# A change to a kernel

A Trainium2 kernel in raw Bass. Each change is traced through the code before it is run; then its result is given, and at the end why.

## The inputs

From the reference program:

~~~python
D_MODEL = 1024
BATCH = 1
SEQ = 128
DEPTH = 2
DEC_BATCH = 1
DEC_SEQ = 256
PAST_LEN = 128
GRID_W = 64
N_EVEN = (DEPTH + 1) // 2
N_ODD = DEPTH // 2
CHUNK = 128
Q_BLOCK = 128
RET_HEADS = 4
RET_DK = 128
RET_DV = 128
ML_HEADS = 4
ML_DK = 128
ML_DV = 128
GQA_HEADS = 8
GQA_KV_HEADS = 2
GQA_HD = 64
DIFF_HEADS = 4
DIFF_DH = 64
ROPE_THETA = 10000.0
PEER_HEADS = 8
N_KEYS = 128
N_EXPERTS = N_KEYS * N_KEYS
PK_DIM = 256
PK_TOPK = 16
PEER_BLOCK = 128
N_MOD = 6
ALPHA = (2 * DEPTH) ** 0.25
BETA = (8 * DEPTH) ** -0.25
LN_EPS = 1e-5
RMS_EPS = 1e-6
EVEN_WIDTHS = (RET_HEADS * RET_DK, RET_HEADS * RET_DK, RET_HEADS * RET_DV, RET_HEADS * RET_DV,
               ML_HEADS * ML_DK, ML_HEADS * ML_DK, ML_HEADS * ML_DV, ML_HEADS * ML_DV, 4 * ML_HEADS)
EVEN_IN = sum(EVEN_WIDTHS)
EVEN_MIX = RET_HEADS * RET_DV + ML_HEADS * ML_DV
ODD_IN = sum(ODD_WIDTHS)
ODD_MIX = GQA_HEADS * GQA_HD + DIFF_HEADS * 2 * DIFF_DH
~~~

The reference program's inputs, by name, type and shape:

~~~text
x_prompt: float32 [1, 128, 1024]
x_sample: float32 [1, 256, 1024]
state_ret: float32 [1, 1, 2, 4, 128, 128]
state_mlstm_C: float32 [1, 1, 2, 4, 128, 128]
state_mlstm_n: float32 [1, 1, 2, 4, 128]
state_mlstm_m: float32 [1, 1, 2, 4]
cache_gqa_k: float32 [1, 1, 128, 2, 64]
cache_gqa_v: float32 [1, 1, 128, 2, 64]
cache_diff_k: float32 [1, 1, 128, 4, 2, 64]
cache_diff_v: float32 [1, 1, 128, 4, 128]
c: float32 [1, 1024]
c_ctx: float32 [1024]
ada_w: float32 [2, 1024, 6144]
ada_b: float32 [2, 6144]
ln_g: float32 [2, 2, 1024]
ln_b: float32 [2, 2, 1024]
even_w_in: float32 [1, 1024, 4112]
even_b_gate: float32 [1, 16]
ret_decay_logit: float32 [1, 2, 4]
ret_gn_g: float32 [1, 512]
ml_gn_g: float32 [1, 512]
even_w_out: float32 [1, 1024, 1024]
odd_w_in: float32 [1, 1024, 2304]
q_norm_g: float32 [1, 64]
k_norm_g: float32 [1, 64]
diff_lambda: float32 [1, 4, 64]
diff_subln_g: float32 [1, 128]
odd_w_out: float32 [1, 1024, 1024]
peer_w_q: float32 [2, 1024, 2048]
peer_sub_keys: float32 [2, 2, 128, 128]
peer_u: float32 [2, 16384, 1024]
peer_v: float32 [2, 16384, 1024]
~~~

## The kernel

This version passes the check below. Parts that the changes do not touch are left out, as marked.

~~~python
from contextlib import ExitStack
import math
import numpy as np
import concourse.bass as bass
from concourse import mybir
from concourse.alu_op_type import AluOpType as ALU
F32 = mybir.dt.float32
F32R = mybir.dt.float32r
BF16 = mybir.dt.bfloat16
U32 = mybir.dt.uint32
ACT = mybir.ActivationFunctionType
AX = mybir.AxisListType.X
P = 128
D = 1024
KB = D // P
TT = 3
T = TT * P
# ... lines 18 to 26 left out
CH = 512
# ... lines 28 to 31 left out
TG = 32
# ... lines 33 to 37 left out
COND = (0, 1, 1)
# ... lines 39 to 46 left out
        self.eng, self.sem, self.n = eng, sem, 0
    def mark(self, ins):
        self.n += 1
        ins.then_inc(self.sem, 1)
    def wait(self):
        self.eng.wait_ge(self.sem, self.n)
    def seq(self, ins):
        self.mark(ins)
        self.wait()
def build(nc, I, O):
# ... lines 57 to 66 left out
    def sb(st, name, shape, dt=F32):
        return st.enter_context(nc.sbuf_tensor(unique(name), shape, dt))
    def ps(st, name, shape, dt=F32):
        return st.enter_context(nc.psum_tensor(unique(name), shape, dt))
    def sem(st, name):
        s = nc.alloc_semaphore(unique(name))
        taken_sems.append(s)
        return s
    with top:
        X = sb(top, "X", [P, TT, D])
# ... lines 77 to 82 left out
        FOLD = sb(top, "ln_fold", [P, 2, KB, 2])
        ROOM = -(-nc.sbuf_base // 32) * 32
        WD = nc.dram_tensor("spread_gates", [P, T // TG, N_KEYS, TG], F32).ap()
        ident = CST[:, C_IDENT:C_IDENT + P]
# ... lines 87 to 129 left out
                def _(sp):
                    sp.dma_start(CT[:, :, :], I["cond_t"]).then_inc(small_in, 16)
                    for m in range(FIRST):
                        if m >= SLOTS:
                            sp.wait_ge(w_used, m - SLOTS + 1)
                        sp.dma_start(W[:, m % SLOTS], ada_half(0, m)).then_inc(w_in[m % SLOTS], 16)
# ... lines 136 to 187 left out
        def transpose_modulate(HT, l, first, split=None, ahead=(), COLS=None, gate=True):
# ... lines 189 to 194 left out
                    sem(st, n) for n in ("turned", "act_took", "dve_took", "gate_done", "gate_cols_ready", "gate_took"))
# ... lines 196 to 200 left out
                def _(sp):
                    load_ahead(sp, ahead)
                @block.tensor
                def _(pe):
                    for kb in range(KB):
                        if kb >= 4:
                            pe.wait_ge(act_took if kb % 2 == 0 else dve_took, kb // 2 - 1)
                        for t in range(TT):
                            mm = pe.transpose(PT[:, kb % 4, t * P:(t + 1) * P], X[:, t, kb * P:(kb + 1) * P], ident)
                        mm.then_inc(turned, 1)
                    if gate:
                        pe.wait_ge(cols, 1)
                    for c in range(2 if gate else 0):
                        for kb in range(KB):
                            mm = pe.matmul(PG[:, c, kb // 4, (kb % 4) * P:(kb % 4 + 1) * P], COLS[:, kb, c, :], ident,
                                           start=True, stop=True)
                    if gate:
                        mm.then_inc(gate_done, 1)
                @block.gpsimd
                def _(pool):
                    if gate:
                        m = MOD[:, l, (first + 2) * KB:(first + 3) * KB, :]
                        pool.tensor_copy(COLS[:, :, :, :], m.unsqueeze(3).broadcast_to([P, KB, 2, P])).then_inc(cols, 1)
                @block.scalar
                def _(act):
                    for kb in range(0, KB, 2):
                        act.wait_ge(turned, kb + 1)
                        act.activation(HT[:, kb, 0:P], PT[:, kb % 4, 0:P], ACT.Identity, scale=mod(first + 1, kb, 0),
                                       bias=mod(first, kb, 0))
                        act.activation(HT[:, kb, P:T], PT[:, kb % 4, P:T], ACT.Identity, scale=mod(first + 1, kb, 1),
                                       bias=mod(first, kb, 1)).then_inc(act_took, 1)
                    if gate:
                        act.wait_ge(gate_done, 1)
                    for c in range(2 if gate else 0):
                        act.activation(GATE[:, c, :], PG[:, c].rearrange("p a n -> p (a n)"), ACT.Copy).then_inc(gate_took, 1)
# ... lines 236 to 289 left out
                def _(sp):
                    for n in range(NCH):
                        if n >= 2:
                            sp.wait_ge(aw_used, n - 1)
                        sp.dma_start(AW[:, n % 2], ada_half(0, FIRST + n)).then_inc(aw_in[n % 2], 16)
                        if n + SLOTS < NCH:
                            sp.wait_ge(w_lo, n + 1)
                            sp.dma_start(W[:, n % SLOTS], I["even_w"][n + SLOTS]).then_inc(w_in[n % SLOTS], 16)
                @block.gpsimd
                def _(pool):
                    pool.memset(GW[:, :, :], 0.0).then_inc(zeroed, 1)
                    pool.memset(GB[:, :], 0.0).then_inc(zeroed, 1)
                    pool.memset(MVA[:, :, :, P:P + 1], 1.0).then_inc(ones_done, 1)
                    pool.wait_ge(zeroed, 2)
                    for kind, at in enumerate((0, 64, 32, 96)):
                        pool.dma_start(GW[:, :, at:at + H], I["even_w_gate"][kind]).then_inc(gate_in, 16)
                        pool.dma_start(GB[at:at + H, :], I["even_b_gate"][kind]).then_inc(gate_in, 16)
                    pool.wait_ge(ones_done, 1)
                    pool.wait_ge(gate_mod, 1)
                    pool.tensor_copy(COLS[:, :, :, :], MOD[:, 0, 2 * KB:3 * KB, :].unsqueeze(3).broadcast_to([P, KB, 2, P])).then_inc(cols_made, 1)
# ... lines 310 to 418 left out
                    def low_part(n):
                        dve.wait_ge(w_hi, n + 1)
                        dve.tensor_tensor(WL[:, n % PARTS], W[:, n % SLOTS], WH[:, n % PARTS].bitcast(F32), ALU.subtract).then_inc(w_lo, 1)
# ... lines 422 to 455 left out
        def retention(QKT, RV, MIX, RT):
            DT, QD, KD, CD = RT
            with ExitStack() as st:
                S0 = sb(st, "state0", [P, 2, H, P])
                SU = sb(st, "state1", [P, 2, H, P])
                NS = sb(st, "prompt_state", [P, 2, H, P])
                AT = sb(st, "att_t", [P, 2, TT, P])
                QF = sb(st, "q_decayed", [P, 2, 2, 2, P])
                KR = sb(st, "k_decayed", [P, 2, 4, P])
                PA = ps(st, "att_ps", [P, 2, CH])
                PK = ps(st, "k_rows_ps", [P, 2, CH])
                PS = ps(st, "state_ps", [P, 2, CH])
# ... lines 468 to 474 left out
                def _(sp):
                    sp.dma_start(S0[:, :, :, :], I["state_ret"]).then_inc(s_in, 16)
                    sp.wait_ge(st_taken, H)
                    sp.dma_start(O["new_ret"], NS[:, :, :, :]).then_inc(out_st, 16)
                    sp.wait_ge(out_st, 16)
# ... lines 480 to 535 left out
                def _(dve):
                    def begin(h):
# ... lines 538 to 542 left out
                        for d in range(2):
                            ins = dve.tensor_tensor(QF[:, h % 2, d, :, :], QKT[:, h, P:T].rearrange("p (t l) -> p t l", t=2),
# ... lines 545 to 549 left out
                    for h in range(H):
                        dve.wait_ge(st_done, h + 1)
                        dve.tensor_copy(NS[:, :, h, :], PS[:, h % 2, 0:2 * P].rearrange("p (d e) -> p d e", d=2))
                        for d in range(2):
                            ins = dve.scalar_tensor_tensor(SU[:, d, h, :], S0[:, d, h, :], CD[:, d * H + h:d * H + h + 1],
# ... lines 555 to 565 left out
        def norm_tile(dve, v, f, t, S, root_in, root_out, scaled):
# ... lines 567 to 573 left out
            dve.tensor_scalar_add(S[2][:, t, 2:3], S[2][:, t, 1:2], LN_EPS).then_inc(root_in, 1)
            dve.wait_ge(root_out, t + 1)
            v.seq(dve.reciprocal(S[2][:, t, 2:3], S[2][:, t, 2:3]))
            dve.tensor_scalar(S[2][:, t, 3:4], S[2][:, t, 0:1], S[2][:, t, 2:3], -1.0, ALU.mult, ALU.mult).then_inc(scaled, 1)
            dve.wait_ge(scaled, t + 1)
        def norm_apply(act, t, S, root_in, root_out, scaled, normed):
# ... lines 580 to 602 stand in the diff
        def restore_x(pool, LN, row_in, step, done):
            pool.wait_ge(row_in, 32)
            for t in range(TT):
                pool.tensor_tensor(X[:, t, :], X[:, t, :], LN[:, 0, :], ALU.mult).then_inc(step, 1)
                pool.wait_ge(step, t + 1)
                pool.tensor_tensor(X[:, t, :], X[:, t, :], LN[:, 1, :], ALU.add).then_inc(done, 1)
# ... lines 609 to 611 left out
        def out_project(MIX, MT, W, w_in, l, HH, HL, ahead, behind, RG=None):
            with ExitStack() as st:
                S = norm_tiles(st)
                HT = sb(st, "next_ht", [P, TT, KB, P])
# ... lines 616 to 619 left out
                PF = ps(st, "f_ps", [P, TT, 2, CH])
                PT = ps(st, "mix_t_ps", [P, 2, CH])
                normed, x_turned, x_taken, scaled = (sem(st, n) for n in ("normed", "x_turned", "x_taken", "scaled"))
# ... lines 623 to 627 left out
                def _(sp):
                    load_ahead(sp, ahead)
                    if RG is None:
                        sp.wait_ge(turned, 2 * TT)
                    else:
                        sp.wait_ge(mix_ready, TT)
                    load_ahead(sp, behind)
                @block.tensor
                def _(pe):
                    for t in range(TT):
                        if RG is not None:
                            pe.wait_ge(mix_ready, t + 1)
                        for half in range(2):
# ... lines 641 to 643 left out
                            for k in range(4):
                                mm = pe.transpose(PT[:, n % 2, k * P:(k + 1) * P], MIX[:, t, 4 * half + k, :], ident)
                            mm.then_inc(turned, 1)
                        pe.wait_ge(taken, 2 * t + 2)
                        pe.wait_ge(w_in, 32)
                        for n in range(2):
# ... lines 650 to 658 stand in the diff
                        act.dma_start(GN[:, :], spread(I["gn_g"], 2 * HW)).then_inc(row_in, 16)
                    for n in range(2 * TT):
                        t, half = divmod(n, 2)
                        if half == 0 and RG is not None:
                            act.wait_ge(hr_in, t + 1)
                            r = HR[:, t * 2 * H:(t + 1) * 2 * H]
                            act.activation(r, r, ACT.Sqrt).then_inc(hr_out, 1)
# ... lines 666 to 675 stand in the diff
                    fold_norm(dve, v, l, 3, 2 * l)
                    for t in range(TT if RG is not None else 0):
                        a, b = t * 2 * H, (t + 1) * 2 * H
                        for h in range(2 * H):
                            v.mark(dve.bn_stats(HS[:, a + h, :], MIX[:, t, h, :]))
                        v.wait()
# ... lines 682 to 687 left out
                        for h in range(2 * H):
                            m = MIX[:, t, h, :]
                            v.mark(dve.tensor_scalar(m, m, HM[:, a + h, 0:1], HR[:, a + h:a + h + 1], ALU.subtract, ALU.mult))
                        v.wait()
                        dve.wait_ge(row_in, 16)
                        m = MIX[:, t, :, :].rearrange("p h e -> p (h e)")
                        v.seq(dve.tensor_tensor(m, m, GN[:, :], ALU.mult))
                        dve.tensor_tensor(m[:, 0:HW], m[:, 0:HW], RG[:, t, :], ALU.mult).then_inc(mix_ready, 1)
# ... lines 696 to 703 stand in the diff
            def at(self, name, offset, shape, dt=F32):
# ... lines 705 to 714 stand in the diff
            if n >= 2:
                pe.wait_ge(g_done, n - 1)
            b = n % 2
            for k in range(KB):
                for part, (u, x) in enumerate(((UH, HH), (UH, HL), (UL, HH))):
# ... lines 720 to 722 left out
        def peer_front(l, M, shared, ada):
            (HH, HL, U, UH, UL, HG, V0, W0, PH_, HD, u_in, uh, ul, h_done, g_done, v0_in, w0_in, WQ, KEY, wq_in, key_in) = shared
            with ExitStack() as st:
# ... lines 726 to 728 left out
                for name, shape, dt in (("q_t", [P, 2, T], F32), ("scores", [P, 2, TT, N_KEYS], F32), ("scores_rest", [P, TT, N_KEYS], F32),
# ... lines 730 to 740 left out
                    if name == "is_digit":
                        LN = M.at("ln_rows", o, [P, 2, D])
# ... lines 743 to 771 left out
                PS = ps(early, "score_ps", [P, CH])
                if ada is not None:
                    PIECES, HALVES, SLOTS = 4 * ADA_CH, 2 * ADA_CH, 4
# ... lines 775 to 792 left out
                def _(sp):
# ... lines 794 to 802 left out
                    def store(g):
                        sp.wait_ge(w_taken, 8 * g + 8)
                        sp.dma_start(WD[:, g].rearrange("p j t -> p (j t)"), WS[:, g % 2].rearrange("p j t -> p (j t)")).then_inc(w_out[g % 2], 16)
# ... lines 806 to 810 left out
                    gates_at = SEL_N + sum(TAIL_N)
                    for n in range(EARLY):
# ... lines 813 to 818 left out
                        if ada is not None and n < SEL_N:
                            for m in range(3 * n + SLOTS, min(3 * n + SLOTS + 3, PIECES)):
                                sp.wait_ge(aw_used, m - SLOTS + 1)
                                sp.dma_start(AW[:, m % SLOTS], ada_piece(m)).then_inc(aw_in[m % SLOTS], 16)
                        if n == gates_at + 5:
# ... lines 824 to 832 stand in the diff
                    sp.dma_start(W0, WD[:, :, EARLY:EARLY + JC, :].rearrange("p g j t -> p g (j t)")).then_inc(w0_in, 16)
                    spill(EARLY // 4 - 1)
                    for s in range(2):
                        sp.wait_ge(hg_out[s], 16 * (EARLY // 8))
                @block.gpsimd
                def _(pool):
                    restore_x(pool, LN, ln_in, x_step, x_back)
                    if ada is not None:
                        pool.wait_ge(aw_used, PIECES)
                    pool.tensor_copy(COLS[:, :, :, :], MOD[:, l, 5 * KB:6 * KB, :].unsqueeze(3).broadcast_to([P, KB, 2, P])).then_inc(cols_made, 1)
                    pool.wait_ge(cols_made, 1)
                @block.tensor
                def _(pe):
# ... lines 846 to 879 left out
                    def hidden(n):
                        hidden_products(pe, PH_, UH, UL, HH, HL, n, uh, ul, g_done, h_done)
# ... lines 882 to 930 left out
                    for t, few in enumerate(TAIL_N):
# ... lines 932 to 934 left out
                        if t < TT:
                            if t == 0:
                                pe.wait_ge(s_taken, SEL_N)
                            if t == 0 and ada is not None:
                                pe.wait_ge(mod_made, 1)
                            picks(t)
                    for h in range(GATE_N):
# ... lines 942 to 949 stand in the diff
                @block.scalar
                def _(act):
# ... lines 952 to 970 left out
                    def gelu(n):
                        act.wait_ge(h_done, n + 1)
                        m, j = divmod(n, 4)
                        if j == 0 and m >= 2:
                            act.wait_ge(hg_out[m % 2], 16 * (m // 2))
                        act.activation(HG[:, m % 2, j, :], PH_[:, n % 2, 0:T], ACT.Gelu_apprx_tanh).then_inc(g_done, 1)
                        high_part(n + 2)
# ... lines 978 to 1021 left out
                    for h in range(GATE_N):
                        for q in range(4 * h, 4 * h + 4):
                            spread_rows(q)
                        if h < 4:
# ... lines 1026 to 1033 stand in the diff
                @block.vector
                def _(dve):
                    v = Steps(dve, v_step)
                    def query_low(b):
                        dve.wait_ge(qh, b + 1)
                        dve.tensor_tensor(WQL[:, b % 2], WQ[:, b // 2 % 2, :, b % 2 * P:b % 2 * P + P], WQH[:, b % 2].bitcast(F32),
                                          ALU.subtract).then_inc(ql, 1)
                    def low_part(n):
                        dve.wait_ge(uh, n + 1)
                        dve.tensor_tensor(UL[:, n % 2, :], U[n // JC % 2][:, n % JC, :], UH[:, n % 2, :].bitcast(F32),
                                          ALU.subtract).then_inc(ul, 1)
# ... lines 1045 to 1097 left out
                    def key_sums(t, c):
                        ins = dve.tensor_reduce(GS[:, t, 1 + c, :], EQ[:, :, :], AX, ALU.add)
# ... lines 1100 to 1125 left out
                    def one_hots(h):
# ... lines 1127 to 1133 left out
                        v.mark(dve.tensor_tensor(pairs(RM[:, :, :]), each(I2), keys, ALU.is_equal))
                        dve.tensor_tensor(pairs(L[:, h % 2]), each(I1), keys, ALU.is_equal)
                        v.wait()
                        for part, g in enumerate((G1, G2, G3)):
# ... lines 1138 to 1148 stand in the diff
                    for b in range(SEL_N):
                        low_part(b + 1)
                        if b + 2 < SEL_N:
                            query_low(b + 2)
# ... lines 1153 to 1161 left out
                    low_part(n + 2)
                    softmax_in()
                    digits()
                    low_part(n + 3)
# ... lines 1166 to 1176 stand in the diff
                        for c in range(2):
                            key_numbers(t, c)
# ... lines 1179 to 1185 stand in the diff
                    low_part(n + 1)
                    split_gate(0)
                    low_part(n + 2)
                    split_gate(1)
                    low_part(n + 3)
# ... lines 1191 to 1193 left out
                    assert n == SEL_N + sum(TAIL_N) + 1
                    one_hots(0)
                    for h in range(GATE_N):
                        if n < EARLY + 2:
                            low_part(n)
# ... lines 1199 to 1204 stand in the diff
        def peer_experts(l, M, shared, out, behind, next_h):
            (HH, HL, U, UH, UL, HG, V0, W0, PH_, HD, u_in, uh, ul, h_done, g_done, v0_in, w0_in, WQ, KEY, wq_in, key_in) = shared
            with ExitStack() as st:
                V1 = M.at("v_slot1", M.phase + 6144, [P, JC, D])
                W1 = M.at("w_ring1", M.phase + 22528, [P, T // TG, JC * TG])
# ... lines 1210 to 1212 left out
                LN = M.at("ln_rows", M.phase + 57344, [P, 2, D])
                S = (M.at("ln_tmp", M.phase + 65536, [P, D]), M.at("ln_stats", M.phase + 69632, [P, 2, 6]),
                     M.at("ln_moments", M.phase + 69696, [P, TT, 4]))
                LATE = N_KEYS - JC
                VHX, VLX = (M.at(n, o, [P, JC, D], F32R) for n, o in (("v_hi_late", M.u), ("v_lo_late", M.u + 16384)))
                AHX, ALX = (M.at(n, o, [P, JC, T], F32R) for n, o in (("act_hi_late", 0), ("act_lo_late", M.u + 32768)))
                HT = M.at("next_ht", M.phase + 6144, [P, TT, KB, P])
                NHH, NHL = next_h if out is None else (None, None)
                V, W = (V0, V1), (W0, W1)
# ... lines 1222 to 1228 stand in the diff
                block = st.enter_context(nc.Block())
                CHUNKS = N_KEYS // JC
                ORDER = [*range(EARLY // JC, CHUNKS), *range(EARLY // JC)]
# ... lines 1232 to 1235 left out
                def _(sp):
# ... lines 1237 to 1256 left out
                    for m in range(2, CHUNKS):
# ... lines 1258 to 1261 left out
                        if 2 <= ORDER[m] < EARLY // JC:
                            load_hidden(ORDER[m])
                    if out is None:
                        sp.wait_ge(vl, LATE)
                        load_ahead(sp, behind)
# ... lines 1267 to 1276 stand in the diff
                        hidden_products(pe, PH_, UH, UL, HH, HL, n, uh, ul, g_done, h_done)
                    def outs(o, t):
                        ah, al, vh_, vl_ = (x[:, o % 2] for x in (AH, AL, VH, VL)) if o < LATE else (x[:, o - LATE] for x in (AHX, ALX, VHX, VLX))
# ... lines 1280 to 1293 left out
                    for t in range(TT):
                        for o in range(LATE, N_KEYS):
                            if t == 0:
# ... lines 1297 to 1305 stand in the diff
                        if n % JC == 0:
                            act.wait_ge(u_in[n // JC % 2], 16 * (n // (2 * JC) + 1))
                        act.activation(UH[:, n % 2, :], U[n // JC % 2][:, n % JC, :], ACT.Copy).then_inc(uh, 1)
# ... lines 1309 to 1316 left out
                    for o in range(N_KEYS):
                        n = BLOCKS[o]
                        if n >= EARLY:
                            act.wait_ge(h_done, n + 1)
                            if n >= EARLY + 2:
                                act.wait_ge(a_made, PLACE[n - 2] + 1)
                            act.activation(G[:, n % 2, :], PH_[:, n % 2, 0:T], ACT.Gelu_apprx_tanh).then_inc(g_done, 1)
                            if n + 2 < N_KEYS:
# ... lines 1325 to 1334 stand in the diff
                    def low_part(n):
                        dve.wait_ge(uh, n + 1)
                        dve.tensor_tensor(UL[:, n % 2, :], U[n // JC % 2][:, n % JC, :], UH[:, n % 2, :].bitcast(F32),
                                          ALU.subtract).then_inc(ul, 1)
# ... lines 1339 to 1363 left out
                    for o in range(N_KEYS):
                        weigh(o)
                        if BLOCKS[o] >= EARLY and BLOCKS[o] + 2 < N_KEYS:
                            low_part(BLOCKS[o] + 2)
                        if o + 1 < N_KEYS:
                            v_part(o + 1)
                    if out is None:
                        fold_norm(dve, v, l + 1, 0, 2 * l + 1)
# ... lines 1372 to 1388 stand in the diff
            M.wq = M.phase + 32768
            st = ExitStack()
            HG = M.at("hidden_ring", 0, [P, 2, 4, T])
            HH = M.at("h_hi", 12288, [P, KB, T], F32R)
            HL = M.at("h_lo", 24576, [P, KB, T], F32R)
            U = tuple(M.at(f"u_slot{n}", M.u + 16384 * n, [P, JC, KB * P]) for n in range(2))
            WQ = M.at("peer_wq", M.wq, [P, 2, KB, 256])
            KEY = M.at("keys_t", M.wq + 16384, [P, 2, N_KEYS])
# ... lines 1397 to 1403 left out
        def peer(l, buffers, out=None, behind=(), next_h=None):
            with ExitStack() as st:
                M, HH, HL, U, HG, WQ, KEY, u_in, wq_in, key_in = buffers[:10]
# ... lines 1407 to 1411 left out
                HD = nc.dram_tensor(unique("hidden_early"), [P, EARLY // 4, 4, T], F32).ap()
                uh, ul, h_done, g_done, v0_in, w0_in = (sem(st, n) for n in (
                    "uh_ready", "ul_ready", "h_done", "g_done", "v_in0", "w_in0"))
                PH_ = ps(st, "hidden_ps", [P, 2, CH])
# ... lines 1416 to 1418 left out
        def odd_project(HH, HL, W, w_in, Z, GS, LN, COLS):
            with ExitStack() as st:
                SLOTS, PARTS, NW = len(w_in), 2, W[0].shape[-1]
                NCH = Z.shape[-1] // NW
                QK_CH, ROPE_CH = -(-(GQ_HEADS + KV_HEADS) * HD // NW), -(-ROPE_HEADS * HD // NW)
                WH, WL = (sb(st, n, [P, PARTS, KB, NW], F32R) for n in ("odd_w_hi", "odd_w_lo"))
# ... lines 1425 to 1431 left out
                ln_in, x_step, x_back, cols_made, gate_rows, gate_taken = (sem(st, n) for n in (
                    "ln_rows_in", "x_step", "x_restored", "gate_cols_made", "gate_rows", "gate_taken"))
                w_hi, w_lo = sem(st, "w_hi_ready"), sem(st, "w_lo_ready")
                g_in, done, taken, v_step, root_in, root_out, rows_ready, out_st = (
                    sem(st, n) for n in ("gain_in", "proj_done", "proj_taken", "v_step", "root_in", "root_out", "rows_ready", "rows_out"))
                block = st.enter_context(nc.Block())
                @block.sync
                def _(sp):
# ... lines 1440 to 1446 stand in the diff
                    sp.dma_start(O["new_gk"], Z[:, 0, 512:640]).then_inc(out_st, 16)
                    sp.dma_start(O["new_dk"], Z[:, 0, 1152:1664]).then_inc(out_st, 16)
                    sp.dma_start(O["new_gv"], Z[:, 0, 1664:1792]).then_inc(out_st, 16)
                    sp.dma_start(O["new_dv"], Z[:, 0, 1792:2304]).then_inc(out_st, 16)
                    sp.wait_ge(out_st, 64)
                @block.gpsimd
                def _(pool):
                    pool.tensor_copy(COLS[:, :, :, :], MOD[:, 1, 2 * KB:3 * KB, :].unsqueeze(3).broadcast_to([P, KB, 2, P])).then_inc(cols_made, 1)
                    restore_x(pool, LN, ln_in, x_step, x_back)
                    pool.wait_ge(cols_made, 1)
                @block.tensor
                def _(pe):
                    for n in range(NCH):
                        if n == 2:
                            pe.wait_ge(cols_made, 1)
                            for c in range(2):
                                for kb in range(KB):
# ... lines 1464 to 1477 stand in the diff
                            mm.then_inc(done, 1)
                @block.scalar
                def _(act):
                    def high_part(n):
# ... lines 1482 to 1488 stand in the diff
                        if n + 1 < NCH:
                            high_part(n + 1)
                        for t in range(TT):
                            item = n * TT + t
                            act.wait_ge(done, item + 1)
                            act.activation(Z[:, t, n * NW:(n + 1) * NW], PJ[:, item % 4, 0:NW], ACT.Copy).then_inc(taken, 1)
                        if n == 3:
                            act.wait_ge(gate_rows, 1)
                            for c in range(2):
                                act.activation(GATE[:, c, :], PG[:, c].rearrange("p a n -> p (a n)"), ACT.Copy).then_inc(gate_taken, 1)
                        if n == QK_CH:
                            act.wait_ge(root_in, 1)
                            act.activation(MS[:, :, :], MS[:, :, :], ACT.Sqrt).then_inc(root_out, 1)
# ... lines 1502 to 1509 stand in the diff
                            z = Z[:, t, 0:NN * HD].rearrange("p (h e) -> p h e", h=NN)
                            v.seq(dve.tensor_tensor(SQ[:, :, :], z, z, ALU.mult))
                            v.seq(dve.tensor_reduce(MS[:, t, :], SQ[:, :, :], AX, ALU.add))
                        dve.tensor_scalar(MS[:, :, :], MS[:, :, :], 1.0 / HD, RMS_EPS, ALU.mult, ALU.add).then_inc(root_in, 1)
# ... lines 1514 to 1523 left out
                    def rotate():
                        dve.wait_ge(taken, TT * ROPE_CH)
                        for t in range(TT):
# ... lines 1527 to 1538 left out
                            for g in range(2):
                                ins = dve.tensor_copy(GS[:, t, g * HD:(g + 1) * HD], Z[:, t, 512 + (1 - g) * HD:512 + (2 - g) * HD])
# ... lines 1541 to 1555 left out
        def attend(Z, GS, MIX, ahead):
            with ExitStack() as st:
# ... lines 1558 to 1561 left out
                E = sb(st, "exp_s", [P, 2, 2, 3 * P])
                ET = sb(st, "exp_t", [P, 2, 2, 3 * P])
                MX = sb(st, "row_max", [P, 2, 2])
                SB = 4
                SU = sb(st, "row_sum", [P, SB, 2])
# ... lines 1567 to 1572 left out
                PS = ps(st, "score_ps", [P, 2, 2, CH])
# ... lines 1574 to 1590 left out
                def _(sp):
                    sp.dma_start(CK[:, 0, :], I["cache_gk"]).then_inc(c_in, 16)
                    for g in range(2):
                        sp.dma_start(CK[:, 1, g * HD:(g + 1) * HD], I["cache_gk"][:, (1 - g) * HD:(2 - g) * HD]).then_inc(c_in, 16)
                    sp.dma_start(CK[:, 2:6, :].rearrange("p b n -> p (b n)"), I["cache_dk"]).then_inc(c_in, 16)
                    sp.dma_start(CV[:, 0:P], I["cache_gv"]).then_inc(c_in, 16)
                    sp.dma_start(CV[:, P:5 * P], I["cache_dv"]).then_inc(c_in, 16)
                    sp.dma_start(LB[:, :], spread(I["diff_lambda"], 4 * HD)).then_inc(l_in, 16)
                    sp.dma_start(SG[:, :], spread(I["diff_subln_g"], P)).then_inc(l_in, 16)
                    load_ahead(sp, ahead)
# ... lines 1601 to 1734 left out
        def mlstm(QKT, MVA, MO, LI, FF, MIX, ahead):
            with ExitStack() as st:
                R = 64
                C0 = sb(st, "mstate0", [P, 2, H, P + 1])
                CU = sb(st, "mstate1", [P, 2, H, P + 1])
# ... lines 1740 to 1773 left out
                def _(sp):
                    sp.dma_start(C0[:, :, :, :], I["state_mlstm"]).then_inc(s_in, 16)
                    sp.wait_ge(zeroed, 1)
                    for d in range(2):
                        sp.dma_start(M0[32 * d:32 * d + H, :], I["state_m"][d]).then_inc(m_in, 16)
                    load_ahead(sp, ahead)
                    sp.wait_ge(m_ready, 1)
                    sp.dma_start(O["new_m"][0], NM[0:H, P - 1:P]).then_inc(out_st, 16)
                    sp.dma_start(O["new_m"][1], NM[32:32 + H, 0:1]).then_inc(out_st, 16)
                    sp.wait_ge(cu_taken, H)
                    sp.dma_start(O["new_mlstm"], NC[:, :, :, :]).then_inc(out_st, 16)
                    sp.wait_ge(out_st, 48)
                @block.gpsimd
                def _(pool):
                    pool.memset(M0[:, :], 0.0).then_inc(zeroed, 1)
                    pool.memset(ONE[:, :], 1.0).then_inc(zeroed, 1)
                    pool.memset(MM[:, :], 0.0).then_inc(zeroed, 1)
                    pool.memset(BB[:, :], 0.0).then_inc(zeroed, 1)
                    pool.memset(SM[:, :, :], 0.0).then_inc(zeroed, 1)
# ... lines 1793 to 1970 left out
            HT = sb(ev, "HT", [P, KB, T])
# ... lines 1972 to 2002 left out
            HT = sb(od, "HT", [P, KB, T])
# ... lines 2004 to 2039 left out
        at = pos[t * P:(t + 1) * P]
# ... lines 2041 to 2111 left out
~~~

## The check

Each version is built for the chip and then run in the instruction-level simulator with its race detector on. The run must end, and the outputs must be finite and agree with the reference within bounds. A version can fail by a data race, a semaphore race, a deadlock, NaN or inf, wrong values, a read of memory that it has not written, or a refusal by the build. The simulator fills memory that was never written with NaN and refuses most reads of bytes that still belong to an earlier tile.

## Change 1, to the kernel above

~~~diff
--- before.py
+++ after.py
@@ -580,23 +580,30 @@
             act.wait_ge(root_in, t + 1)
             act.activation(S[2][:, t, 2:3], S[2][:, t, 2:3], ACT.Sqrt).then_inc(root_out, 1)
             act.wait_ge(scaled, t + 1)
-            act.activation(X[:, t, :], X[:, t, :], ACT.Identity, scale=S[2][:, t, 2:3], bias=S[2][:, t, 3:4]).then_inc(normed, 1)
-        def turn_tile(pe, PT, t, normed, taken, turned):
-            pe.wait_ge(normed, t + 1)
-            if t:
-                pe.wait_ge(taken, t)
-            for kb in range(KB):
-                mm = pe.transpose(PT[:, kb // 4, kb % 4 * P:(kb % 4 + 1) * P], X[:, t, kb * P:(kb + 1) * P], ident)
-            mm.then_inc(turned, 1)
-        def fold_tile(act, PT, HT, t, turned, taken):
+            for half in range(2):
+                x = X[:, t, half * CH:(half + 1) * CH]
+                act.activation(x, x, ACT.Identity, scale=S[2][:, t, 2:3], bias=S[2][:, t, 3:4]).then_inc(normed, 1)
+        def turn_tile(pe, PO, t, normed, turned):
+            for half in range(2):
+                pe.wait_ge(normed, 2 * t + half + 1)
+                for kb in range(4):
+                    at = (4 * half + kb) * P
+                    mm = pe.transpose(PO[:, t, half, kb * P:(kb + 1) * P], X[:, t, at:at + P], ident)
+                mm.then_inc(turned, 1)
+        def fold_tile(act, PO, HT, t, turned, taken):
             c = COND[t]
-            act.wait_ge(turned, t + 1)
-            for kb in range(KB):
-                ins = act.activation(HT[:, t, kb, :], PT[:, kb // 4, kb % 4 * P:(kb % 4 + 1) * P], ACT.Identity,
+            act.wait_ge(turned, 2 * t + 1)
+            for kb in range(4):
+                ins = act.activation(HT[:, t, kb, :], PO[:, t, 0, kb * P:(kb + 1) * P], ACT.Identity,
                                      scale=FOLD[:, 0, kb, c:c + 1], bias=FOLD[:, 1, kb, c:c + 1])
             ins.then_inc(taken, 1)
-        def split_tile(dve, v, HT, HH, HL, t, taken):
-            at = slice(t * P, (t + 1) * P)
+        def split_tile(dve, v, PO, HT, HH, HL, t, turned, taken):
+            at, c = slice(t * P, (t + 1) * P), COND[t]
+            dve.wait_ge(turned, 2 * t + 2)
+            for kb in range(4, KB):
+                v.mark(dve.tensor_scalar(HT[:, t, kb, :], PO[:, t, 1, (kb - 4) * P:(kb - 3) * P], FOLD[:, 0, kb, c:c + 1],
+                                         FOLD[:, 1, kb, c:c + 1], ALU.mult, ALU.add))
+            v.wait()
             dve.wait_ge(taken, t + 1)
             v.seq(dve.tensor_copy(HH[:, :, at], HT[:, t, :, :]))
             v.seq(dve.tensor_tensor(HL[:, :, at], HT[:, t, :, :], HH[:, :, at].bitcast(F32), ALU.subtract))
@@ -650,9 +657,11 @@
                             for k in range(KB):
                                 mm = pe.matmul(PF[:, t, n, :], MT[:, k, t * P:(t + 1) * P], W[:, n, k, :],
                                                start=(k == 0), stop=(k == KB - 1))
+                            if t == TT - 1 and n == 0:
+                                turn_tile(pe, PF, 0, normed, x_turned)
                         mm.then_inc(f_done, 1)
-                    for t in range(TT):
-                        turn_tile(pe, PT, t, normed, x_taken, x_turned)
+                    for t in range(1, TT):
+                        turn_tile(pe, PF, t, normed, x_turned)
                 @block.scalar
                 def _(act):
                     if RG is not None:
@@ -666,10 +675,12 @@
                         act.wait_ge(turned, n + 1)
                         act.activation(MT[:, 4 * half:4 * half + 4, t * P:(t + 1) * P],
                                        PT[:, n % 2, :].rearrange("p (k l) -> p k l", k=4), ACT.Copy).then_inc(taken, 1)
-                    for t in range(TT):
+                    for t in range(TT - 1):
                         norm_apply(act, t, S, root_in, root_out, scaled, normed)
-                    for t in range(TT):
-                        fold_tile(act, PT, HT, t, x_turned, x_taken)
+                    for t in range(TT - 1):
+                        fold_tile(act, PF, HT, t, x_turned, x_taken)
+                    norm_apply(act, TT - 1, S, root_in, root_out, scaled, normed)
+                    fold_tile(act, PF, HT, TT - 1, x_turned, x_taken)
                 @block.vector
                 def _(dve):
                     v = Steps(dve, v_step)
@@ -696,8 +707,10 @@
                     for t in range(TT):
                         dve.wait_ge(f_done, t + 1)
                         norm_tile(dve, v, PF[:, t].rearrange("p a n -> p (a n)"), t, S, root_in, root_out, scaled)
-                    for t in range(TT):
-                        split_tile(dve, v, HT, HH, HL, t, x_taken)
+                        if t == 1:
+                            split_tile(dve, v, PF, HT, HH, HL, 0, x_turned, x_taken)
+                    for t in range(1, TT):
+                        split_tile(dve, v, PF, HT, HH, HL, t, x_turned, x_taken)
         class Map:
             def __init__(self, base, size):
                 self.base, self.size = base, size
@@ -705,10 +718,11 @@
                 n = math.prod(shape[1:]) * (2 if dt == BF16 else 4)
                 assert offset % 32 == 0 and offset + n <= self.size, (name, offset, n, self.size)
                 return nc.alloc_sbuf_tensor_at(unique(name), shape, dt, offset=self.base + offset)[(slice(None),) * len(shape)]
-        EARLY = 64
+        EARLY = 72
         SEL_N = 2 * PH
-        TAIL_N, GATE_N, LAST_N = (9, 3, 3, 4), T // 16, 5
-        assert SEL_N + sum(TAIL_N) + GATE_N + LAST_N == EARLY
+        TAIL_N, GATE_N, LAST_N = (11, 4, 4, 4), T // 16, 5
+        IN_TURN = [2 if h % 6 == 2 else 1 for h in range(GATE_N)]
+        assert SEL_N + sum(TAIL_N) + sum(IN_TURN) + LAST_N == EARLY
         def hidden_products(pe, PH_, UH, UL, HH, HL, n, uh, ul, g_done, h_done):
             pe.wait_ge(uh, n + 1)
             pe.wait_ge(ul, n + 1)
@@ -824,9 +838,9 @@
                             sp.wait_ge(v_gate, TT)
                             sp.wait_ge(gate_rows, 4)
                             sp.dma_start(V0.rearrange("p j n -> p (j n)"), I["peer_v"][l, EARLY // JC].rearrange("p j d -> p (j d)")).then_inc(v0_in, 16)
-                        g, odd = divmod(n - gates_at, 2)
-                        if odd and 0 <= g < T // TG:
-                            store(g)
+                        for g in range(T // TG):
+                            if n == gates_at + sum(IN_TURN[:2 * g + 2]) - 1:
+                                store(g)
                     for g in range(2):
                         sp.wait_ge(w_out[g], 16 * (T // TG // 2))
                     sp.wait_ge(w_done, T // 4)
@@ -942,8 +956,9 @@
                         gates(h)
                         if h < 4:
                             gate_row(h)
-                        hidden(n)
-                        n += 1
+                        for _ in range(IN_TURN[h]):
+                            hidden(n)
+                            n += 1
                     for _ in range(LAST_N):
                         hidden(n)
                         n += 1
@@ -1026,8 +1041,9 @@
                             c, half = divmod(h, 2)
                             act.wait_ge(gate_rows, h + 1)
                             act.activation(GATE[:, c, half * CH:(half + 1) * CH], PT[:, :], ACT.Copy).then_inc(gate_taken, 1)
-                        gelu(n)
-                        n += 1
+                        for _ in range(IN_TURN[h]):
+                            gelu(n)
+                            n += 1
                     for _ in range(LAST_N):
                         gelu(n)
                         n += 1
@@ -1138,11 +1154,11 @@
                             ins = dve.tensor_tensor(pairs(R[:, h % 2, part]), pairs(RM[:, :, :]), each(g), ALU.mult)
                         ins.then_inc(lr_ready, 1)
                         dve.wait_ge(lr_ready, h + 1)
+                    query_low(0)
                     if ada is not None:
                         for n in range(2):
                             dve.memset(PR[:, n, :], 0.0).then_inc(rows_zero, 1)
                         dve.tensor_reduce(PICK[:, :], ident.rearrange("p (j c) -> p c j", j=4), AX, ALU.add).then_inc(pick_made, 1)
-                    query_low(0)
                     query_low(1)
                     low_part(0)
                     v.mark(dve.tensor_copy(IO[:, :], iota[:, 0:TOPK]))
@@ -1166,11 +1182,14 @@
                     v.seq(dve.tensor_copy(IB[:, :, :, :], IX[:, :, :, :]))
                     digit_pairs()
                     low_part(n + 4)
+                    n += 2
                     if ada is not None:
                         dve.wait_ge(mod_turned, HALVES)
                         mod_add(dve, v, ada, PM, 0, N_MOD)
                         dve.sem_inc(mod_made, 1)
+                    low_part(n + 3)
                     softmax_out()
+                    low_part(n + 4)
                     v.mark(dve.tensor_copy(IOB[:, :], iota))
                     n += 5
                     for t in range(TT):
@@ -1179,7 +1198,7 @@
                             low_part(n)
                             n += 1
                             key_sums(t, c)
-                            if c == 0:
+                            if c == 0 or t:
                                 low_part(n)
                                 n += 1
                     low_part(n)
@@ -1199,6 +1218,9 @@
                             n += 1
                         if h + 1 < GATE_N:
                             one_hots(h + 1)
+                        if IN_TURN[h] == 2:
+                            low_part(n)
+                            n += 1
                     while n < EARLY + 2:
                         low_part(n)
                         n += 1
@@ -1222,7 +1244,7 @@
                 PO = ps(st, "out_ps", [P, TT, 2, CH])
                 v_in, w_in = (v0_in, sem(st, "v_in1")), (w0_in, sem(st, "w_in1"))
                 hg_in = [sem(st, f"hidden_in{n}") for n in range(2)]
-                x_ready = sem(st, "x_ready")
+                x_ready, x_step, x_last = sem(st, "x_ready"), sem(st, "x_step"), sem(st, "x_last")
                 (row_in, v_step, vh, vl, a_made, a_done, o_done, root_in, root_out, x_out, f_done, scaled, normed, x_turned, x_taken) = (
                     sem(st, n) for n in ("row_in", "v_step", "vh_ready", "vl_ready", "a_made", "a_done", "o_done", "root_in", "root_out",
                                          "x_out", "f_done", "scaled", "normed", "x_turned", "x_taken"))
@@ -1267,10 +1289,14 @@
                     else:
                         sp.dma_start(LN[:, 0, :], spread(I["ln_g"][l, 1:2, :], D)).then_inc(row_in, 16)
                         sp.dma_start(LN[:, 1, :], spread(I["ln_b"][l, 1:2, :], D)).then_inc(row_in, 16)
-                        for t in range(TT):
+                        for t in range(TT - 1):
                             sp.wait_ge(x_ready, t + 1)
                             sp.dma_start(out[t], X[:, t, :]).then_inc(x_out, 16)
-                        sp.wait_ge(x_out, 16 * TT)
+                        for half in range(2):
+                            c = slice(half * CH, (half + 1) * CH)
+                            sp.wait_ge(x_last, half + 1)
+                            sp.dma_start(out[TT - 1][:, c], X[:, TT - 1, c]).then_inc(x_out, 16)
+                        sp.wait_ge(x_out, 16 * (TT + 1))
                 @block.tensor
                 def _(pe):
                     def hidden(n):
@@ -1297,9 +1323,11 @@
                                 pe.wait_ge(a_done, o + 1)
                                 pe.wait_ge(vl, o + 1)
                             mm = outs(o, t)
+                            if t == TT - 1 and o == LATE + 2 and out is None:
+                                turn_tile(pe, PO, 0, normed, x_turned)
                         mm.then_inc(f_done, 1)
-                    for t in range(TT if out is None else 0):
-                        turn_tile(pe, PH_, t, normed, x_taken, x_turned)
+                    for t in range(1, TT if out is None else 0):
+                        turn_tile(pe, PO, t, normed, x_turned)
                 @block.scalar
                 def _(act):
                     def high_part(n):
@@ -1325,10 +1353,27 @@
                                 high_part(n + 2)
                         if o + 1 < N_KEYS:
                             v_part(o + 1)
-                    for t in range(TT):
-                        norm_apply(act, t, S, root_in, root_out, scaled, normed)
-                    for t in range(TT if out is None else 0):
-                        fold_tile(act, PH_, HT, t, x_turned, x_taken)
+                    norm_apply(act, 0, S, root_in, root_out, scaled, normed)
+                    norm_apply(act, 1, S, root_in, root_out, scaled, normed)
+                    if out is None:
+                        fold_tile(act, PO, HT, 0, x_turned, x_taken)
+                        norm_apply(act, 2, S, root_in, root_out, scaled, normed)
+                        fold_tile(act, PO, HT, 1, x_turned, x_taken)
+                        fold_tile(act, PO, HT, 2, x_turned, x_taken)
+                    else:
+                        act.wait_ge(root_in, TT)
+                        act.activation(S[2][:, 2, 2:3], S[2][:, 2, 2:3], ACT.Sqrt).then_inc(root_out, 1)
+                @block.gpsimd
+                def _(pool):
+                    if out is not None:
+                        pool.wait_ge(row_in, 32)
+                        for t in range(TT - 1):
+                            x = X[:, t, :]
+                            pool.wait_ge(normed, 2 * t + 2)
+                            pool.tensor_tensor(x, x, LN[:, 0, :], ALU.mult).then_inc(x_step, 1)
+                            pool.wait_ge(x_step, t + 1)
+                            pool.tensor_tensor(x, x, LN[:, 1, :], ALU.add).then_inc(x_ready, 1)
+                        pool.wait_ge(x_ready, TT - 1)
                 @block.vector
                 def _(dve):
                     v = Steps(dve, v_step)
@@ -1372,17 +1417,16 @@
                     for t in range(TT):
                         dve.wait_ge(f_done, t + 1)
                         norm_tile(dve, v, PO[:, t].rearrange("p a n -> p (a n)"), t, S, root_in, root_out, scaled)
-                        if out is not None:
-                            x = X[:, t, :]
-                            if t == 0:
-                                dve.wait_ge(row_in, 32)
-                            dve.wait_ge(normed, t + 1)
-                            v.seq(dve.tensor_tensor(x, x, LN[:, 0, :], ALU.mult))
-                            dve.tensor_tensor(x, x, LN[:, 1, :], ALU.add).then_inc(x_ready, 1)
+                    for t in range(TT if out is None else 0):
+                        split_tile(dve, v, PO, HT, NHH, NHL, t, x_turned, x_taken)
                     if out is not None:
-                        dve.wait_ge(x_ready, TT)
-                    for t in range(TT if out is None else 0):
-                        split_tile(dve, v, HT, NHH, NHL, t, x_taken)
+                        x, t = X[:, TT - 1, :], TT - 1
+                        dve.wait_ge(row_in, 32)
+                        for half in range(2):
+                            c = slice(half * CH, (half + 1) * CH)
+                            v.seq(dve.scalar_tensor_tensor(x[:, c], x[:, c], S[2][:, t, 0:1], LN[:, 0, c], ALU.subtract, ALU.mult))
+                            dve.scalar_tensor_tensor(x[:, c], x[:, c], S[2][:, t, 2:3], LN[:, 1, c], ALU.mult, ALU.add).then_inc(x_last, 1)
+                        dve.wait_ge(x_last, 2)
         def peer_buffers(l):
             M = Map(ROOM, nc.sbuf_usable_end - ROOM)
             M.u, M.picks, M.v0, M.phase = 36864, 86016, 93696, 110080
@@ -1440,7 +1484,7 @@
                     sp.dma_start(LN[:, 0, :], spread(I["ln_g"][0, 1:2, :], D)).then_inc(ln_in, 16)
                     sp.dma_start(LN[:, 1, :], spread(I["ln_b"][0, 1:2, :], D)).then_inc(ln_in, 16)
                     for n in range(SLOTS, NCH):
-                        sp.wait_ge(w_lo, n - SLOTS + 1)
+                        sp.wait_ge(w_lo, 2 * (n - SLOTS) + 2)
                         sp.dma_start(W[n % SLOTS], I["odd_w"][n]).then_inc(w_in[n % SLOTS], 16)
                     sp.wait_ge(rows_ready, 1)
                     sp.wait_ge(taken, TT * (NCH - 1) + 1)
@@ -1464,14 +1508,15 @@
                                     mm = pe.matmul(PG[:, c, kb // 4, (kb % 4) * P:(kb % 4 + 1) * P], COLS[:, kb, c, :], ident,
                                                    start=True, stop=True)
                             mm.then_inc(gate_rows, 1)
-                        pe.wait_ge(w_hi, n + 1)
-                        pe.wait_ge(w_lo, n + 1)
                         hi, lo = WH[:, n % PARTS], WL[:, n % PARTS]
                         for t in range(TT):
                             item = n * TT + t
                             if item >= 4:
                                 pe.wait_ge(taken, item - 3)
                             for k in range(KB):
+                                if t == 0 and k % 4 == 0:
+                                    pe.wait_ge(w_hi, 2 * n + k // 4 + 1)
+                                    pe.wait_ge(w_lo, 2 * n + k // 4 + 1)
                                 for part, (w, h) in enumerate(((hi, HH), (hi, HL), (lo, HH))):
                                     mm = pe.matmul(PJ[:, item % 4, 0:NW], h[:, k, t * P:(t + 1) * P], w[:, k, :],
                                                    start=(k == 0 and part == 0), stop=(k == KB - 1 and part == 2))
@@ -1482,7 +1527,8 @@
                         act.wait_ge(w_in[n % SLOTS], 16 * (n // SLOTS + 1))
                         if n >= PARTS:
                             act.wait_ge(done, TT * (n - PARTS + 1))
-                        act.activation(WH[:, n % PARTS], W[n % SLOTS], ACT.Copy).then_inc(w_hi, 1)
+                        for a in range(0, KB, 4):
+                            act.activation(WH[:, n % PARTS, a:a + 4], W[n % SLOTS][:, a:a + 4], ACT.Copy).then_inc(w_hi, 1)
                     act.dma_start(QG[:, :], spread(I["qk_norm_g"], 2 * HD)).then_inc(g_in, 16)
                     high_part(0)
                     for n in range(NCH):
@@ -1502,8 +1548,10 @@
                 @block.vector
                 def _(dve):
                     def low_part(n):
-                        dve.wait_ge(w_hi, n + 1)
-                        dve.tensor_tensor(WL[:, n % PARTS], W[n % SLOTS], WH[:, n % PARTS].bitcast(F32), ALU.subtract).then_inc(w_lo, 1)
+                        for a in range(0, KB, 4):
+                            dve.wait_ge(w_hi, 2 * n + a // 4 + 1)
+                            dve.tensor_tensor(WL[:, n % PARTS, a:a + 4], W[n % SLOTS][:, a:a + 4], WH[:, n % PARTS, a:a + 4].bitcast(F32),
+                                              ALU.subtract).then_inc(w_lo, 1)
                     def mean_squares():
                         dve.wait_ge(taken, TT * QK_CH)
                         for t in range(TT):
~~~

### Trace

1. Hunks in order.
- norm_apply makes two half writes of X, so `normed` rises by 2 per tile. turn_tile writes `PO[:, t, half]`. fold_tile (ACT) takes half 0, and split_tile (DVE) takes half 1.
- out_project: tile 0 turns inside the PE loop at t=2, n=0. The ACT and DVE orders change.
- EARLY 64→72, TAIL_N, IN_TURN; the SP store points; the PE, ACT and DVE counters.
- `query_low(0)` moves ahead of the PR memsets. Two `low_part` calls surround `softmax_out`, and `if c == 0 or t` adds more.
- peer_experts: x_step and x_last are new. Tile 0 turns at o == LATE+2, Pool restores tiles 0 and 1, DVE finishes tile 2, and the last tile is stored in two halves.
- odd_project: w_hi and w_lo count half slots.

2. Banks. `PF = ps(st, "f_ps", [P, TT, 2, CH])` with CH = 512 fp32 gives 2 KiB per (t, half): six banks, and PT's two make eight. Each turned half fits one bank exactly. fold_tile reads (t,0) on ACT and split_tile reads (t,1) on DVE, so they never share a bank. The Trainium skill's PSUM page says any two engines in one bank and quadrant collide, reads included; the bank split respects that. A transpose clears bits only in its own bank, so it leaves the open sum in another bank alone.

3. Does turn_tile overwrite PF[:,0] while norm_tile still reads it? PE waits `normed` ≥ 1. That comes from ACT after `scaled` ≥ 1, which comes from DVE after tile 0's statistics, square root and reciprocal. The statistics follow the read of PF[:,0]; the left-out lines 567-573 hold that read, and the chain root_in → root_out → scaled follows it. Half 1 waits `normed` ≥ 2. The counts 2t+half+1 run 1,2 / 3,4 / 5,6 against two increments per tile. It closes.

4. Can out_project hang at t=2, n=0? PE has issued the t=2 transposes and passed `taken` ≥ 6 already, so ACT is past its copies and reaches norm_apply(0). That needs root_in 1, hence f_done 1, which PE gave at the end of t=0. norm_apply(1) needs f_done 2, also given. DVE after norm_tile(1) enters split_tile(0): `turned` ≥ 2 comes from PE's inline turn, and `taken` ≥ 1 from ACT's fold_tile(0), which follows norm_apply(1) and waits only `turned` ≥ 1. fold_tile(1) waits `turned` ≥ 3: PE gives it after the last matmuls, with normed 3,4 in hand. norm_apply(2) needs DVE's norm_tile(2), after split_tile(0). No cycle. `mm` inside turn_tile is local; f_done rides on the n=1 matmul.

5. Early writes of HH and HL: split_tile(0) can now write them while PE multiplies t=2 from MT and W. Do they alias? HH sits at Map offset 12288 and HL at 24576, ending at 36864. The placement of MIX, MT and W is in left-out lines, so the printed lines show no overlap; some risk remains. next_ht is the function's own tile.

6. split_tile reads HT complete: half 1 by its own marked ops followed by `v.wait()`, half 0 after `taken` ≥ t+1. FOLD is made by DVE before norm_tile and reaches ACT through root_in. tensor_scalar with a PSUM input, an SBUF output and two fp32 [P,1] scalars is legal.

7. EARLY sums. 16+11+4+4+4 = 39. IN_TURN has 2 at h = 2, 8, 14, 20, giving 28; with 5 more the total is 72. The HG ring makes 18 groups, 9 per slot, matching `16 * (EARLY // 8)` = 144. EARLY//JC = 18 is even, as 16 was. ORDER and PLACE derive from EARLY.

8. DVE counter. The old assert wants 36. The tail after the `n += 5` point adds 9, and the split_gate stretch adds 5 if the left-out lines hold a fifth low_part, so `n` is 22 there and 17 earlier. New: low_part(21), n = 19, low_part(22), low_part(23), n = 24. The t loop adds 3+4+4 = 11 for 35, and 5 more makes 40 = 16+23+1, the assert. No index repeats or is skipped.

9. Lookahead. PE runs hidden 16..26 before picks(0): DVE makes up to 23 before the loop and 24,25,26 in t=0. Then 27..30 meets t=1's four, 31..34 meets t=2's, and 35..38 meets 35..39. At h=0, hidden 39 is ready. At h=2, hidden 41 and 42 meet low parts from h=1 and h=2; the extra low_part(43) after one_hots(3) waits on gelu(41)'s high part, whose hidden(41) comes after gates(2) and gate_row(2) and before gates(3). At h=23 `n` is 68, and the while loop ends at 74. It closes. Part of the ACT tail is left out.

10. Stores: g=0 falls at n = 39+2-1 = 40 as before, and g=1 at 39+5-1 = 43, the last hidden of h=3. g=11 falls at 66 < 72. store(g) waits 8g+8 spreads, made in h ≤ 2g+1 before that gelu. All twelve run once. Moving `query_low(0)` up only makes it wait on `qh` before PR's memsets. ACT's opening order is left out; nothing printed ties its first qh to rows_zero.

11. peer_experts with out None. At t=2, o=LATE+2, f_done is 2 and a_done and vl were waited at t=0. ACT runs apply 0, apply 1, fold 0, apply 2, fold 1, fold 2; apply 2 needs f_done 3, which PE gives after the inline turn. HT lies over V1 (phase+6144). fold 0 now writes it before the last matmuls, yet V1's readers finished by vl, which PE passed before x_turned. The matmuls read VHX, VLX, AHX and ALX elsewhere. NHH is still written after norm_tile(2).

12. With out given. Pool waits normed 2 and 4, row_in 32, and x_step between its two operations; all operands are SBUF. ACT does tile 2's Sqrt at root_in 3, so norm_tile(2) completes. DVE computes ((x-mean)·g)·rstd+b in each half, v.seq between, the same value as before. Four stores give x_out 64 = 16·(TT+1). x_last counts 1 then 2 from one engine.

13. odd_project: w_hi rises by 2 per slot. PE waits 2n+1 and 2n+2 at k = 0 and 4 of t=0. SP reloads W after w_lo 2(n-SLOTS)+2, past both readers. WL is reused only after w_hi, which ACT gives after `done`. The gate matmuls at n=2 use other tiles.

14. No fault follows from the printed lines. The riskiest new access is PE's transpose into PF or PO tile 0 while later sums run; `pe.wait_ge(normed, 2 * t + half + 1)` closes it. The unseen placement of HH against MT and W is the remaining doubt. The forecast is a pass.

Verdict before the run: it passes the check (chance of passing: 80 in 100).

### Result

The version passed the check. It also gave the right result on a Trainium2 chip.

## Why change 1 passed

A near version deadlocked:

~~~text
DeadlockException: Deadlock detected!
simulate(): machine quiescent with 35 timeline(s) still parked — deadlock:
  core 0 I-2815: parked on SemWait { wait: SyncWait { sync_type: semaphore, id: 105, ant_name: Some("normed_1"), wait_mode: sem_ge_imm, wait_value: Some(1), wait_reg: None }, receive_overhead_ns: 29 }
  core 0 I-2891: parked on SemWait { wait: SyncWait { sync_type: semaphore, id: 116, ant_name: Some("turned_4"), wait_mode: sem_ge_imm, wait_value: Some(5), wait_reg: None }, receive_overhead_ns: 8 }
[cut]
~~~

From that version to this one:

~~~diff
--- before.py
+++ after.py
@@ -658,8 +658,9 @@
                                 mm = pe.matmul(PF[:, t, n, :], MT[:, k, t * P:(t + 1) * P], W[:, n, k, :],
                                                start=(k == 0), stop=(k == KB - 1))
+                            if t == TT - 1 and n == 0:
+                                turn_tile(pe, PF, 0, normed, x_turned)
                         mm.then_inc(f_done, 1)
-                        if t:
-                            turn_tile(pe, PF, t - 1, normed, x_turned)
-                    turn_tile(pe, PF, TT - 1, normed, x_turned)
+                    for t in range(1, TT):
+                        turn_tile(pe, PF, t, normed, x_turned)
                 @block.scalar
                 def _(act):
@@ -675,8 +676,9 @@
                         act.activation(MT[:, 4 * half:4 * half + 4, t * P:(t + 1) * P],
                                        PT[:, n % 2, :].rearrange("p (k l) -> p k l", k=4), ACT.Copy).then_inc(taken, 1)
-                    norm_apply(act, 0, S, root_in, root_out, scaled, normed)
-                    for t in range(1, TT):
-                        fold_tile(act, PF, HT, t - 1, x_turned, x_taken)
+                    for t in range(TT - 1):
                         norm_apply(act, t, S, root_in, root_out, scaled, normed)
+                    for t in range(TT - 1):
+                        fold_tile(act, PF, HT, t, x_turned, x_taken)
+                    norm_apply(act, TT - 1, S, root_in, root_out, scaled, normed)
                     fold_tile(act, PF, HT, TT - 1, x_turned, x_taken)
                 @block.vector
@@ -706,7 +708,8 @@
                         dve.wait_ge(f_done, t + 1)
                         norm_tile(dve, v, PF[:, t].rearrange("p a n -> p (a n)"), t, S, root_in, root_out, scaled)
-                        if t:
-                            split_tile(dve, v, PF, HT, HH, HL, t - 1, x_turned, x_taken)
-                    split_tile(dve, v, PF, HT, HH, HL, TT - 1, x_turned, x_taken)
+                        if t == 1:
+                            split_tile(dve, v, PF, HT, HH, HL, 0, x_turned, x_taken)
+                    for t in range(1, TT):
+                        split_tile(dve, v, PF, HT, HH, HL, t, x_turned, x_taken)
         class Map:
             def __init__(self, base, size):
~~~

The easiest break is the inline transposition of tile 0 in `out_project`. `turn_tile` begins with `pe.wait_ge(normed, ...)`. `normed` comes from ACT's `norm_apply`, which ACT reaches only after all six copies in `for n in range(2 * TT)`, each behind `act.wait_ge(turned, n + 1)`. PE must therefore issue tile 2's two groups of transposes before it waits on `normed`.

`if t == TT - 1 and n == 0:` keeps that order. At t = 2, PE has incremented `turned` to 6 and passed `pe.wait_ge(taken, 2 * t + 2)`, that is 6, so ACT has finished its copies. `f_done` is 2, which lets norms 0 and 1 proceed.

The near version had `if t:` and `turn_tile(pe, PF, t - 1, normed, x_turned)`. After tile 1's matmuls PE waits for `normed` ≥ 1, while `turned` stands at 4 and ACT's copy n = 4 needs 5. The message shows this pair: "normed_1" at value 1 (I-2815) and "turned_4" at value 5 (I-2891). The message names no engine, but in the printed code of `out_project` only PE's `turn_tile` waits for `normed` ≥ 1 and only ACT's copy loop waits for `turned` ≥ 5. The deciding rule comes from the code and the message: a wait blocks the later instructions of its queue, so the cycle cannot clear.

The trace in hindsight. The forecast was right. Step 4 decided it: it noted `taken` ≥ 6 before the inline turn, the very fact the near version lacked. Step 10 is false in "falls at n = 39+2-1 = 40 as before": the old `gates_at` was 16 + 19 = 35, so the old store 0 fell at n = 36; only its offset of 1 from `gates_at` is unchanged. Steps 3, 5, 8, 9 and 10 rested partly on left-out lines: the reads in `norm_tile`, the placement of MIX, MT and W, a fifth low_part, the ACT tail and ACT's opening order. The pass in the simulator and the right chip result settle those doubts for this kernel.

To carry over. When a PE wait on a later stage is moved into an earlier loop, count what the signalling engine must consume first, and check that PE has already issued all of it before that wait.
